# A change to a kernel

A Trainium2 kernel in raw Bass. Each change is traced through the code before it is run; then its result is given, and at the end why.

## The inputs

From the reference program:

~~~python
D_MODEL = 1024
BATCH = 1
SEQ = 256
DEPTH = 2
CTX_LEN = 256
GRID_W = 64
N_MOD = 6
CONV_DIM = 512
CONV_K = 31
MLA_HEADS = 8
Q_LORA = 384
KV_LORA = 256
QK_NOPE = 64
QK_ROPE = 32
V_HEAD = 64
QK_HEAD = QK_NOPE + QK_ROPE
AXIS_PAIRS = QK_ROPE // 4
ROPE_THETA = 10000.0
SOFTMAX_SCALE = 1.0 / math.sqrt(QK_HEAD)
Q_BLOCK = 128
GMLP_DIM = 512
GMLP_GROUPS = 8
GMLP_GROUP_DIM = GMLP_DIM // GMLP_GROUPS
CHUNK = 128
N_BRANCH = 3
COL_Q = 2 * CONV_DIM
COL_KV = COL_Q + Q_LORA
COL_KR = COL_KV + KV_LORA
COL_GM = COL_KR + QK_ROPE
COL_GATE = COL_GM + 2 * GMLP_DIM
IN_DIM = COL_GATE + N_BRANCH * D_MODEL
D_FF = 2816
N_EXPERTS = 8
TOP_K = 2
D_FF_EXPERT = 3584
MOE_BLOCK = 128
N_DENSE_LAYERS = (DEPTH + 1) // 2
N_MOE_LAYERS = DEPTH // 2
RMS_EPS = 1e-6
LN_EPS = 1e-5
kernel_name = "hybrid_conv_mla_gmlp_moe_dit"
~~~

The reference program's inputs, by name, type and shape:

~~~text
x: float32 [1, 256, 1024]
c: float32 [1, 1024]
ctx: float32 [1, 256, 1024]
c_ctx: float32 [1024]
w_mod: float32 [2, 1024, 6144]
b_mod: float32 [2, 6144]
norm_g: float32 [2, 4, 1024]
w_in: float32 [2, 1024, 5792]
b_gate: float32 [2, 3072]
conv_dw: float32 [2, 31, 512]
conv_db: float32 [2, 512]
conv_ln_g: float32 [2, 512]
conv_ln_b: float32 [2, 512]
w_conv_out: float32 [2, 512, 1024]
q_norm_g: float32 [2, 384]
w_uq: float32 [2, 384, 768]
kv_norm_g: float32 [2, 256]
w_ukv: float32 [2, 256, 1024]
w_attn_out: float32 [2, 512, 1024]
gmlp_ln_g: float32 [2, 512]
gmlp_ln_b: float32 [2, 512]
w_spatial: float32 [2, 8, 128, 128]
b_spatial: float32 [2, 8, 128]
w_gmlp_out: float32 [2, 512, 1024]
w_out: float32 [2, 1024, 1024]
ffn_w13: float32 [1, 1024, 5632]
ffn_w2: float32 [1, 2816, 1024]
router_w: float32 [1, 1024, 8]
moe_w13: float32 [1, 8, 1024, 7168]
moe_w2: float32 [1, 8, 3584, 1024]
~~~

## The kernel

This version passes the check below. Parts that the changes do not touch are left out, as marked.

~~~python
from contextlib import ExitStack
import numpy as np
import concourse.bass as bass
from concourse import mybir
F32 = mybir.dt.float32
F32R = mybir.dt.float32r
I32 = mybir.dt.int32
U32 = mybir.dt.uint32
ACT = mybir.ActivationFunctionType
ALU = mybir.AluOpType
AX = mybir.AxisListType
P = 128
D = 1024
KD = D // P
LAT = 256
TOK = 512
LAYERS = 2
# ... lines 18 to 31 left out
CH = 1024
RAW = 4
# ... lines 34 to 44 left out
NPAR = 0
# ... lines 46 to 49 left out
HN = FFE // 8
# ... lines 51 to 62 left out
EN = 12 * QUARTERS
ERAW = 6
# ... lines 65 to 81 stand in the diff
        for i in range(4):
            for s in ("cg", "ca"):
# ... lines 84 to 96 left out
        for f in range(8):
            for key, fed in [(("gate", L, f, b), [("gate", L, f, b)]) for b in range(3)] + [
# ... lines 99 to 106 stand in the diff
        if L == 0:
            k0 = 0
            for g, n in enumerate(FF_GROUPS):
                for k in range(k0, k0 + n):
# ... lines 111 to 121 stand in the diff
    return ({c: i for i, c in enumerate(chunks)}, {a: i for i, a in enumerate(accs)},
            {a: i for i, a in enumerate(parts)})
CHUNK, ACC, PART = plan()
# ... lines 125 to 131 left out
    def next(self, s, k=1):
        self.n[s] = self.n.get(s, 0) + k
        return self.n[s]
def build(nc, A, out):
    with ExitStack() as ctx:
        at = [16512]
        def place(name, shape, dt, where=None):
            size = 4 * int(np.prod(shape[1:]))
            if where is None:
                where = at[0]
                at[0] += (size + 31) // 32 * 32
            return nc.alloc_sbuf_tensor_at(name, shape, dt, offset=where)
        def sem(name):
            return ctx.enter_context(nc.semaphore(name))
        hres = place("hres", [P, KD, TOK], F32)
        par = [place(f"par{L}", [P, NPAR], F32) for L in range(LAYERS)]
# ... lines 148 to 154 stand in the diff
        rstd = place("rstd", [P, TOK], F32)
        rdiag = rstd[:, 0:2 * P].rearrange("p (t q) -> p t q", t=2)
# ... lines 157 to 161 left out
        negmax = place("negmax", [P, 2], F32)
# ... lines 163 to 170 stand in the diff
        wlo = [place(f"wlo{i}", [P, CH], F32R) for i in range(SPLIT)]
        ah = place("ah", [P, KD, TOK], F32R)
        al = place("al", [P, KD, TOK], F32R)
        u0 = at[0]
# ... lines 175 to 179 left out
        gm0 = at[0]
        gmh = place("gmh", [P, 4, TOK], F32R)
        gml = place("gml", [P, 4, TOK], F32R)
        at[0] = gm0
        cnh = place("cnh", [P, 5, TOK], F32R)
# ... lines 185 to 195 stand in the diff
        krt = place("krt", [P, 2, TOK], F32, w1 + 24576)
        kT = place("kT", [QK_HEAD, HEADS, TOK], F32, w1)
# ... lines 198 to 204 left out
        vtok = place("vtok", [P, 4, CONV], F32, w1 + 16384)
        sq4 = place("sq4", [P, 4, TOK], F32, w1 + 24576)
# ... lines 207 to 220 stand in the diff
        e_ftok = at[0]
# ... lines 222 to 243 left out
        before = [place(f"before{i}", [P, 16], F32) for i in range(2)]
        assert at[0] <= r0 + 4 * 4 * HN
        at[0] = r0
# ... lines 247 to 252 left out
        S = place("S", [P, 2, SLOTS], F32)
# ... lines 254 to 257 left out
        ids_f = place("ids_f", [P, BLOCKS], F32)
# ... lines 259 to 265 stand in the diff
        STAT, MISC = ps[2], ps[3]
        sc_bank = ps[4:6]
# ... lines 268 to 273 stand in the diff
        w_hi = sem("w_hi")
        w_lo = sem("w_lo")
        chunk_used = sem("chunk_used")
        part = sem("part")
# ... lines 278 to 284 stand in the diff
        mean_psum = sem("mean_psum")
        sumsq_psum = sem("sumsq_psum")
        ysq_used = sem("ysq_used")
        std_ready = sem("std_ready")
        rdiag_ready = sem("rdiag_ready")
        norm_t = sem("norm_t")
        x_hi = sem("x_hi")
# ... lines 292 to 342 left out
        def p_(L, name, i=0, n=1):
            c = PCOL[name] + i
            return par[L][:, c:c + n]
        def streams(n):
# ... lines 347 to 358 stand in the diff
            return (0, TOK) if t < 2 else (LAT, TOK)
# ... lines 360 to 385 stand in the diff
                        sp.dma_start(bsp[:], A["bsp"][L]).then_inc(layer_landed, 16)
            sp.wait_ge(chunk_used, total)
            sp.dma_start(iota[:], A["iota"]).then_inc(const_landed, 16)
            sp.dma_start(U[:], A["upper"]).then_inc(const_landed, 16)
            sp.dma_start(rw[:], A["rw"]).then_inc(const_landed, 16)
# ... lines 391 to 408 left out
            sp.wait_ge(e_lo, n_iter * EN + (EPRE + ERAW))
            for half in range(2):
                sp.wait_ge(fin_ready, KD // 2 * (half + 1))
# ... lines 412 to 417 stand in the diff
            def mm3(dst, wh, wl, xh, xl, first, last):
# ... lines 419 to 421 left out
            def weights(key):
                c = CHUNK[key]
                pe.wait_ge(w_lo, c + 1)
                return whi[c % SPLIT], wlo[c % SPLIT]
            def bank(key):
                a = ACC[key]
                if a >= 2:
                    pe.wait_ge(acc_free[a % 2], a // 2)
                return acc_bank[a % 2]
# ... lines 431 to 440 left out
            def stat_bank():
                if n.n.get(sumsq_psum):
                    pe.wait_ge(std_ready, n.n[sumsq_psum])
            def sum_squares(nk, src, ntok):
                stat_bank()
                for k in range(nk):
                    pe.wait_ge(sq_ready, n.next(sq_ready))
# ... lines 448 to 498 stand in the diff
                for t in ("kv1", "kr"):
# ... lines 500 to 555 left out
                def values(u):
# ... lines 557 to 562 left out
                    for i in range(nk):
                        mm = pe.matmul(o_bank[u % 2][64 * h:64 * h + 64, 0:P],
                                       V[:, lo // P + i, (2 * j + h) * VH:(2 * j + h + 1) * VH],
# ... lines 566 to 578 stand in the diff
                    column_tile(("gu", L, i), ah, al, KD, nq)
                    if i == 0:
                        stat_bank()
                        taken(pe, ("gv", L, 3))
                        for k in range(4):
                            mm = pe.matmul(STAT[:, 0:nq], ones[:], vT[:, k, 0:nq], start=(k == 0), stop=(k == 3))
                        mm.then_inc(mean_psum, 1)
# ... lines 586 to 611 left out
                xl_seen += 8
# ... lines 613 to 634 stand in the diff
                    column_tile(("out", L, f), mh, ml, KD, nq, wait_x=xw if f == 0 else None)
                    if f == 1:
                        stat_bank()
                    if f >= 1:
                        pe.wait_ge(sq_ready, n.next(sq_ready))
                        pe.matmul(STAT[:, 0:nq], ones[:], ysq[:, (f - 1) % 2, 0:nq], start=(f == 1), stop=False,
                                  skip_group_check=True).then_inc(ysq_used, 1)
                pe.wait_ge(sq_ready, n.next(sq_ready))
# ... lines 643 to 649 stand in the diff
                    k0 = 0
# ... lines 651 to 664 stand in the diff
                                pe.wait_ge(sq_ready, n.next(sq_ready))
                                pe.matmul(STAT[:], ones[:], fh[:, (f - 1) % 2, :], start=(f == 1), stop=False,
                                          skip_group_check=True).then_inc(ysq_used, 1)
# ... lines 668 to 781 left out
        def _(act):
            n = Counts()
            hi_done = [0]
            def round_to(c_last):
                while hi_done[0] <= min(c_last, len(CHUNK) - 1):
                    c = hi_done[0]
                    act.wait_ge(raw_landed[c % RAW], 16 * (c // RAW + 1))
                    if c >= SPLIT:
                        act.wait_ge(chunk_used, c - SPLIT + 1)
                    nc.scalar.copy(whi[c % SPLIT][:], raw[c % RAW][:]).then_inc(w_hi, 1)
                    hi_done[0] += 1
            def chain(ins):
                ins.then_inc(act_chain, 1)
                act.wait_ge(act_chain, n.next(act_chain))
            def await_acc(key, chunk=None):
                round_to(CHUNK[chunk or key] + 2)
                act.wait_ge(chunk_used, CHUNK[chunk or key] + 1)
                return acc_bank[ACC[key] % 2], acc_free[ACC[key] % 2]
# ... lines 800 to 803 left out
            def root(ntok, inv_n, which):
# ... lines 805 to 812 stand in the diff
                                             bias=modT[:, s, 24 * which + k:24 * which + k + 1]).then_inc(x_hi, 1)
# ... lines 814 to 851 stand in the diff
                    act.wait_ge(free, ACC[(name, L)] // 2 + 1)
                    nc.scalar.activation(sq5[:, t, 0:ntok], c32[:, t, 0:ntok], ACT.Square).then_inc(sq_ready, 1)
# ... lines 854 to 884 left out
                for t in range(4):
                    key = ("uv", L, t)
                    b, free = await_part(key, ("uv", L)) if t < 3 else await_acc(key, ("uv", L))
# ... lines 888 to 893 stand in the diff
                        if (h, t) == (0, 0):
                            for hh_ in range(2):
                                key = ("uq", L, j, hh_)
                                b, free = (await_acc if hh_ else await_part)(key, ("uq", L, j))
# ... lines 898 to 922 left out
                    if s >= 3:
                        u = s - 3
                        j, h, t = units[u]
# ... lines 926 to 931 stand in the diff
                for i in range(4):
                    b, free = await_acc(("gu", L, i))
# ... lines 934 to 953 left out
                for i in range(4):
                    act.wait_ge(sp_done, 4 * L + i + 1)
                    nc.scalar.copy(gmh[:, i, 0:nq], uT[:, i, 0:nq]).then_inc(x_hi, 1)
                for f in range(8):
                    for b_ in range(3):
# ... lines 959 to 966 stand in the diff
                            for i in range(4):
                                act.wait_ge(norm_t, n.next(norm_t))
                                nc.scalar.activation(vT[:, i, 0:nq], cacc[:, i, 0:nq], ACT.Silu,
                                                     bias=p_(L, "conv_ln_b", i),
# ... lines 971 to 979 stand in the diff
                for f in range(8):
                    b, free = await_acc(("out", L, f))
                    nc.scalar.copy(y16[:, f, 0:nq], b[:, 0:nq]).then_inc(free, 1)
# ... lines 983 to 988 left out
                for k in range(KD):
                    act.wait_ge(res_ready, n.next(res_ready))
# ... lines 991 to 996 stand in the diff
                        for i in range(ng):
                            k = k0 + i
                            b, free = await_acc(("fa", k))
# ... lines 1000 to 1013 stand in the diff
                                    act.wait_ge(ysq_used, n.next(ysq_used))
                                nc.scalar.activation(fh[:, f % 2, :], y16[:, f, :], ACT.Square).then_inc(sq_ready, 1)
# ... lines 1016 to 1093 left out
        def _(dve):
# ... lines 1095 to 1097 left out
            def rest_to(c_last):
                while lo_done[0] <= min(c_last, len(CHUNK) - 1):
                    c = lo_done[0]
                    dve.wait_ge(w_hi, c + 1)
                    dve.tensor_tensor(wlo[c % SPLIT][:], raw[c % RAW][:], whi[c % SPLIT][:].bitcast(F32),
                                      ALU.subtract).then_inc(w_lo, 1)
                    lo_done[0] += 1
            def chain(ins):
                ins.then_inc(dve_chain, 1)
                dve.wait_ge(dve_chain, n.next(dve_chain))
            def await_acc(key, chunk=None):
                rest_to(CHUNK[chunk or key] + 2)
                dve.wait_ge(chunk_used, CHUNK[chunk or key] + 1)
                return acc_bank[ACC[key] % 2], acc_free[ACC[key] % 2]
# ... lines 1112 to 1115 left out
            def invert(ntok):
                dve.wait_ge(std_ready, n.next(std_ready))
                chain(dve.reciprocal(rstd[:, 0:ntok], std[:, 0:ntok]))
# ... lines 1119 to 1127 stand in the diff
                                                     modc[:, 2 * which, s, k:k + 1], rstd[:, lo:hi],
                                                     ALU.mult, ALU.mult).then_inc(norm_t, 1)
                    if k and dst_l is not None:
                        for i, (lo, hi, s) in enumerate(sts):
                            dve.wait_ge(x_hi, n.next(x_hi))
                            ins = dve.scalar_tensor_tensor(
                                dst_l[:, k - 1, lo:hi], t16[:, k - 1, lo:hi],
                                modT[:, s, 24 * which + k - 1:24 * which + k],
                                dst_h[:, k - 1, lo:hi].bitcast(F32), ALU.add, ALU.subtract)
                            if i == len(sts) - 1:
                                ins.then_inc(x_lo, 1)
# ... lines 1139 to 1148 left out
            def taps(count):
                for _ in range(count):
# ... lines 1151 to 1160 left out
                    if t == 0:
                        ins = dve.tensor_scalar(acc, src, w, p_(L, "conv_db", i), ALU.mult, ALU.add)
                    else:
                        dve.wait_ge(tap_done[i], (TAPS - 1) * L + t)
# ... lines 1165 to 1172 stand in the diff
                for s in range(2):
                    for w in range(2):
                        scale, gate = slice(24 * w + 8, 24 * w + 16), slice(24 * w + 16, 24 * w + 24)
                        if lo <= scale.start < hi:
                            chain(dve.scalar_tensor_tensor(modc[:, 2 * w, s, :], modT[:, s, scale], 1.0,
                                                           p_(L, "norm_g", 16 * w, 8), ALU.add, ALU.mult))
# ... lines 1179 to 1205 stand in the diff
                dve.tensor_tensor(krt[64:96, 0, 0:LAT], krt[64:96, 0, 0:LAT], krt[64:96, 1, 0:LAT],
                                  ALU.add).then_inc(free, 1)
# ... lines 1208 to 1237 left out
                for s in range(len(units) + 4):
# ... lines 1239 to 1264 left out
                    if s >= 4:
                        u = s - 4
                        j, h, t = units[u]
                        dve.wait_ge(x_hi, n.next(x_hi))
                        rows = slice(64 * h, 64 * h + 64)
                        dve.tensor_tensor(ol[rows, j, t * P:(t + 1) * P], o_bank[u % 2][rows, 0:P],
                                          oh[rows, j, t * P:(t + 1) * P].bitcast(F32),
                                          ALU.subtract).then_inc(o_ready, 1)
                    taps(TAPS_UNIT[L])
                for i in range(4):
                    rest_to(CHUNK[("gv", L, i)] + 2)
                    taps(TAPS_GV)
                def centre(x):
                    chain(dve.tensor_scalar(rstd[:, 0:nq], STAT[:, 0:nq], 1.0 / CONV, None, ALU.mult))
                    for i in range(4):
                        dve.tensor_tensor(x[:, i, 0:nq], x[:, i, 0:nq], rstd[:, 0:nq], ALU.subtract).then_inc(sub_ready, 1)
# ... lines 1281 to 1314 left out
                for f in range(8):
# ... lines 1316 to 1331 left out
                    dve.tensor_tensor(m0, m0, gsig[:, 2, 0:nq], ALU.add).then_inc(norm_t, 1)
# ... lines 1333 to 1345 stand in the diff
                            k = k0 + i
                            rest_to(CHUNK[("fa", k)] + 2)
                            b, free = await_acc(("fg", k))
# ... lines 1349 to 1504 left out
def tiles(w):
    k, n = w.shape[0] // P, w.shape[1]
    w = w.reshape(k, P, n).transpose(1, 0, 2).reshape(P, k * n)
    if k * n < CH:
        w = np.concatenate([w, w[:, :CH - k * n]], axis=1)
    return w
def dense_chunk(a, key):
# ... lines 1512 to 1520 stand in the diff
        kr = w_in[L, :, COL_KR:COL_KR + 32]
        return tiles(np.concatenate([kr, kr, kr, kr[:, SWAP]], axis=1))
    if kind in ("ca", "cg", "gu", "gv"):
        c = {"ca": 0, "cg": CONV, "gu": COL_GM, "gv": COL_GM + CONV}[kind] + key[2] * P
        return tiles(w_in[L, :, c:c + P])
    if kind in ("uk", "uv"):
# ... lines 1527 to 1541 left out
    if kind in ("fa", "fg"):
# ... lines 1543 to 1550 left out
    for c, (kind, q, half, p) in enumerate(ECHUNKS):
# ... lines 1552 to 1557 left out
    row, col = (t // 64).astype(np.float32), (t % 64).astype(np.float32)
# ... lines 1559 to 1564 left out
def kernel(**inputs):
# ... lines 1566 to 1569 left out
    arrays = {
# ... lines 1571 to 1575 left out
        "ident": np.eye(P, dtype=np.float32),
# ... lines 1577 to 1583 stand in the diff
            LAYERS, 4, P, P).transpose(0, 2, 1, 3),
# ... lines 1585 to 1590 left out
    A = {k: nc.dram_tensor(f"in_{k}", v.shape, F32, kind="ExternalInput").ap() for k, v in arrays.items()}
# ... lines 1592 to 1595 left out
~~~

## The check

Each version is built for the chip and then run in the instruction-level simulator with its race detector on. The run must end, and the outputs must be finite and agree with the reference within bounds. A version can fail by a data race, a semaphore race, a deadlock, NaN or inf, wrong values, a read of memory that it has not written, or a refusal by the build. The simulator fills memory that was never written with NaN and refuses most reads of bytes that still belong to an earlier tile. The race detector takes semaphore waits and drains, with what follows from them, as order. Queue order serves between TensorE's matmuls and transposes, except in the row-tile case below; on another engine it does not order a compute instruction's write after an earlier compute instruction's read, whatever the distance. It also counts as data races, when nothing orders them, two engines on one PSUM bank and 32-partition quadrant, reads included; two matmuls from different row tiles of one tiling mode into one bank and quadrant; and two Pool instructions in which different Q7 cores both read or both write the same 16 partitions, the cores being counted from each operand's start partition. A wait on an engine's compute instruction covers its earlier compute instructions. Most reads of SBUF or PSUM bytes last written under another tensor's name are refused, padding included.

## Change 1, to the kernel above

~~~diff
--- before.py
+++ after.py
@@ -65,17 +65,15 @@
 ESPLIT = 6
 BLOCKS_MIN, BLOCKS_MAX = 4, 11
 BLOCKS = BLOCKS_MAX + 1
-MOD_FIRST = (4, 0)
+VECS = 6
+MOD_START = 2 * KD
+MOD_A = 3
+MOD_B = 8
+MODS = [(L, g, k) for L in range(LAYERS) for g in range(VECS) for k in range(KD)]
+MOD_COL = 256
 def plan():
     chunks, accs = [], []
-    between = {L: [("mod", L, n, kp) for n in range(MOD_FIRST[L], 12) for kp in range(4)] for L in range(LAYERS)}
-    def mod_between(L):
-        if between[L]:
-            chunks.append(between[L].pop(0))
     for L in range(LAYERS):
-        for n in range(MOD_FIRST[L]):
-            chunks += [("mod", L, n, kp) for kp in range(4)]
-            accs.append(("mod", L, n))
         for t in ("kv0", "kv1", "kr", "q0", "q1", "q2"):
             chunks.append((t, L))
             accs.append((t, L))
@@ -99,8 +97,6 @@
                     (("br", L, f), [("br", L, f, 0), ("br", L, f, 1)]), (("brg", L, f), [("br", L, f, 2)])]:
                 chunks.append(key)
                 accs += fed
-                if L == 0 and f:
-                    mod_between(0)
         for f in range(8):
             chunks.append(("out", L, f))
             accs.append(("out", L, f))
@@ -111,11 +107,9 @@
                     for s in ("fa", "fg"):
                         chunks.append((s, k))
                         accs.append((s, k))
-                        mod_between(1)
                 for f in range(8):
                     chunks.append(("f2", g, f))
                     accs.append(("f2", g, f))
-                    mod_between(1)
                 k0 += n
     parts = [a for a in accs if (a[0] in ("uk", "uv") and a[2] < 3) or (a[0] == "uq" and a[3] == 0)
              or (a[0] == "br" and a[3] == 0)]
@@ -148,7 +142,7 @@
         ident = place("ident", [P, P], F32)
         ones = place("ones", [P, P], F32)
         rope = place("rope", [P, LAT], F32)
-        sel2 = place("sel2", [4, 2], F32)
+        sel8 = place("sel8", [P, 8], F32)
         modT = place("modT", [P, 2, 48], F32)
         modc = place("modc", [P, 4, 2, 8], F32)
         eps = place("eps", [P, 2], F32)
@@ -163,8 +157,10 @@
         rsum = place("rsum", [P, 2], F32)
         rinv = place("rinv", [P, 2], F32)
         rowmax = place("rowmax", [P, 2], F32)
-        cs32 = place("cs32", [P, KD, 2], F32)
-        c4 = place("c4", [P, KD, 4], F32R)
+        moe_base = at[0]
+        cst = place("cst", [P, KD, 32], F32)
+        cs32 = place("cs32", [P, KD, 2], F32, at[0] + 1024)
+        modrow = [place(f"modrow{i}", [P, 256], F32) for i in range(2)]
         base = at[0]
         raw = [place(f"raw{i}", [P, CH], F32) for i in range(RAW)]
         whi = [place(f"whi{i}", [P, CH], F32R) for i in range(SPLIT)]
@@ -185,11 +181,13 @@
         cnl = place("cnl", [P, 5, TOK], F32R)
         w0 = at[0]
         t16 = place("t16", [P, KD, TOK], F32, w0)
-        modrow = [place(f"modrow{i}", [4, 512], F32, u0 + 20480 + 2048 * i) for i in range(2)]
-        modrow_g = [place(f"modrow_g{i}", [4, 512], F32, w0 + 34816 + 2048 * i) for i in range(2)]
+        mod_s = ([place(f"mod_s{i}", [P, CH], F32, u0 + 4096 * i) for i in range(13)]
+                 + [place(f"mod_s{i}", [P, CH], F32, w0 + 16384 + 4096 * (i - 13)) for i in range(13, MOD_START)])
+        mod_b = [place(f"mod_b{i}", [P, CH], F32, u0 + 20480 + 4096 * i) for i in range(MOD_B)]
         UPW = 4 * 2 * (LAT + 2 * PAD) * 4
         up = place("up", [P, 4, 2, LAT + 2 * PAD], F32, w0)
         w1 = w0 + (UPW + 31) // 32 * 32
+        mod_a = [place(f"mod_a{i}", [P, CH], F32, w) for i, w in enumerate((u0, u0 + 4096, w1 + 37888))]
         c32 = place("c32", [P, 5, TOK], F32, w1)
         sq5 = place("sq5", [P, 5, TOK], F32, w1 + 10240)
         csig = place("csig", [P, 2, TOK], F32, w1 + 20480)
@@ -207,14 +205,14 @@
         mh = place("mh", [P, KD, TOK], F32R, w0)
         ml = place("ml", [P, KD, TOK], F32R, w0 + 16384)
         gsig = place("gsig", [P, 3, TOK], F32, w1 + 32768)
-        msum = place("msum", [P, 2, TOK], F32, w1 + 38912)
+        msum = place("msum", [P, 2, TOK], F32, gm0 + 16384)
         y16 = place("y16", [P, KD, TOK], F32, u0)
         ysq = place("ysq", [P, 2, TOK], F32, u0 + 16384)
         hh = place("hh", [P, KD, TOK], F32R, w0)
         hl = place("hl", [P, KD, TOK], F32R, w0 + 16384)
         fsil = place("fsil", [P, 2, TOK], F32, w0 + 32768)
         fh = place("fh", [P, 2, TOK], F32, w0 + 36864)
-        at[0] = base
+        at[0] = moe_base
         eraw = [place(f"eraw{i}", [P, ECH], F32) for i in range(ERAW)]
         ehi = [place(f"ehi{i}", [P, ECH], F32R) for i in range(ESPLIT)]
         elo = [place(f"elo{i}", [P, ECH], F32R) for i in range(ESPLIT)]
@@ -259,7 +257,7 @@
         ids_i = place("ids_i", [P, BLOCKS], I32)
         niter_i = place("niter_i", [P, 1], I32)
         assert at[0] <= nc.sbuf_usable_end, at[0]
-        fT = place("fT", [P, KD, LAT], F32, base)
+        fT = place("fT", [P, KD, LAT], F32, moe_base)
         msq = place("msq", [P, D], F32, e_ftok)
         ps = [ctx.enter_context(nc.psum_tensor(f"bank{i}", [P, 512], F32)) for i in range(8)]
         acc_bank = ps[0:2]
@@ -268,6 +266,8 @@
         TB = ps[6]
         o_bank = (ps[7], ps[3])
         const_landed = sem("const_landed")
+        ones_landed = sem("ones_landed")
+        par_landed = sem("par_landed")
         xt_landed = sem("xt_landed")
         layer_landed = sem("layer_landed")
         raw_landed = [sem(f"raw_landed{i}") for i in range(RAW)]
@@ -278,7 +278,12 @@
         acc_free = [sem("acc_free0"), sem("acc_free1")]
         act_chain = sem("act_chain")
         dve_chain = sem("dve_chain")
+        c_landed = sem("c_landed")
         c_ready = sem("c_ready")
+        mods_landed = [sem(f"mods_landed{i}") for i in range(MOD_START)]
+        moda_landed = [sem(f"moda_landed{i}") for i in range(MOD_A)]
+        modb_landed = [sem(f"modb_landed{i}") for i in range(MOD_B)]
+        mod_used = sem("mod_used")
         modcol_done = sem("modcol_done")
         mod_rows = sem("mod_rows")
         sq_ready = sem("sq_ready")
@@ -347,12 +352,8 @@
             return [(0, LAT, 0)] + ([(LAT, TOK, 1)] if n == TOK else [])
         def live(L):
             return TOK if L < LAYERS - 1 else LAT
-        def row_buffer(L, g):
-            return (modrow_g if L == 0 and g >= MOD_FIRST[0] else modrow)[g % 2]
-        def rows_between():
-            rows = [(L, g) for L in range(LAYERS) for g in range(MOD_FIRST[L], 12)]
-            return {L: [(g, kp, rows.index((L, g))) for M, g in rows if M == L for kp in range(4)]
-                    for L in range(LAYERS)}
+        def mod_bank(v):
+            return STAT[:, v % 2 * 256:v % 2 * 256 + 256] if 2 <= v < VECS else sc_bank[v % 2][:, 0:256]
         UNITS = {L: [(j, h, t) for j in range(4) for h in range(2) for t in range(live(L) // P)]
                  for L in range(LAYERS)}
         def keys_of(t):
@@ -360,26 +361,29 @@
         def taken(eng, key):
             a = ACC[key]
             eng.wait_ge(acc_free[a % 2], a // 2 + 1)
-        n_const = 7
+        n_const = 2
         block = ctx.enter_context(nc.Block())
         @block.sync
         def _(sp):
-            sp.dma_start(cs32[:], A["cvec"]).then_inc(const_landed, 16)
-            sp.dma_start(ident[:], A["ident"]).then_inc(const_landed, 16)
-            sp.dma_start(ones[:], A["ones"]).then_inc(const_landed, 16)
-            sp.dma_start(rope[:], A["rope"]).then_inc(const_landed, 16)
-            sp.dma_start(sel2[:], A["sel2"]).then_inc(const_landed, 16)
-            for L in range(LAYERS):
-                sp.dma_start(par[L][:], A["par"][L]).then_inc(const_landed, 16)
+            sp.dma_start(cs32[:], A["cvec"]).then_inc(c_landed, 16)
+            sp.dma_start(sel8[:], A["sel8"]).then_inc(c_landed, 16)
+            sp.dma_start(hres[:], A["xT"]).then_inc(xt_landed, 16)
+            sp.dma_start(ones[:], A["ones"]).then_inc(ones_landed, 16)
+            for i in range(MOD_START):
+                sp.dma_start(mod_s[i][:], A["mod"][i]).then_inc(mods_landed[i], 16)
+                if i == KD:
+                    for L in range(LAYERS):
+                        sp.dma_start(par[L][:], A["par"][L]).then_inc(par_landed, 16)
             total = len(CHUNK)
             for c in range(total):
                 if c >= RAW:
                     sp.wait_ge(w_lo, c - RAW + 1)
                 sp.dma_start(raw[c % RAW][:], A["dense"][c]).then_inc(raw_landed[c % RAW], 16)
-                if c == RAW:
-                    sp.dma_start(hres[:], A["xT"]).then_inc(xt_landed, 16)
+                if c == RAW - 1:
+                    sp.dma_start(ident[:], A["ident"]).then_inc(const_landed, 16)
+                    sp.dma_start(rope[:], A["rope"]).then_inc(const_landed, 16)
                 for L in range(LAYERS):
-                    if c == CHUNK[("mod", L, 2, 0)]:
+                    if c == CHUNK[("q0", L)]:
                         if L:
                             sp.wait_ge(sp_done, 4 * L)
                         sp.dma_start(wsT[:], A["wsT"][L]).then_inc(layer_landed, 16)
@@ -412,6 +416,18 @@
                 ks = slice(KD // 2 * half, KD // 2 * (half + 1))
                 sp.dma_start(out[:, ks, :], hres[:, ks, 0:LAT]).then_inc(out_landed, 16)
             sp.wait_ge(out_landed, 32)
+        @block.gpsimd
+        def _(pool):
+            for i in range((VECS - 2) * KD):
+                pool.wait_ge(mod_used, MOD_START + max(i - MOD_A + 1, 0))
+                pool.dma_start(mod_a[i % MOD_A][:], A["mod"][MOD_START + i]).then_inc(moda_landed[i % MOD_A], 16)
+            pool.wait_ge(chunk_used, CHUNK[("brg", 0, 7)] + 1)
+            for i in range(VECS * KD):
+                if i == MOD_B - 1:
+                    pool.wait_ge(chunk_used, CHUNK[("out", 0, 0)] + 1)
+                if i >= MOD_B:
+                    pool.wait_ge(mod_used, VECS * KD + i - MOD_B + 1)
+                pool.dma_start(mod_b[i % MOD_B][:], A["mod"][VECS * KD + i]).then_inc(modb_landed[i % MOD_B], 16)
         @block.tensor
         def _(pe):
             n = Counts()
@@ -448,51 +464,61 @@
                     mm = pe.matmul(STAT[:, 0:ntok], ones[:], src(k), start=(k == 0), stop=(k == nk - 1))
                 mm.then_inc(sumsq_psum, 1)
                 n.next(sumsq_psum)
-            def mod_product(L, g, kp, b):
-                wh, wl = weights(("mod", L, g, kp))
-                for kk in range(2):
-                    pe.matmul(b[0:4, :], c4[:, 2 * kp + kk, :], wh[:, kk * 512:kk * 512 + 512],
-                              start=(kp + kk == 0), stop=False, skip_group_check=True)
-                    mm = pe.matmul(b[0:4, :], c4[:, 2 * kp + kk, :], wl[:, kk * 512:kk * 512 + 512],
-                                   start=False, stop=(kp == 3 and kk == 1), skip_group_check=True)
-                mm.then_inc(chunk_used, 1)
-            def turn_rows(L, g):
+            mod_next = [0]
+            def mod_chunk():
+                i = mod_next[0]
+                mod_next[0] += 1
+                v, k = i // KD, i % KD
+                if i < MOD_START:
+                    pe.wait_ge(mods_landed[i], 16)
+                    w = mod_s[i]
+                elif i < VECS * KD:
+                    pe.wait_ge(moda_landed[(i - MOD_START) % MOD_A], 16 * ((i - MOD_START) // MOD_A + 1))
+                    w = mod_a[(i - MOD_START) % MOD_A]
+                else:
+                    pe.wait_ge(modb_landed[(i - VECS * KD) % MOD_B], 16 * ((i - VECS * KD) // MOD_B + 1))
+                    w = mod_b[(i - VECS * KD) % MOD_B]
+                if k == 0 and v >= 2:
+                    pe.wait_ge(mod_rows, v - 1)
+                b = mod_bank(v)
                 for j in range(4):
-                    m = 4 * g + j
-                    mm = pe.matmul(MISC[:, 2 * m:2 * m + 2], row_buffer(L, g)[:, j * P:(j + 1) * P],
-                                   sel2[:], start=True, stop=True, skip_group_check=True)
+                    mm = pe.matmul(b[32 * j:32 * j + 32, :], cst[:, k, :], w[:, 256 * j:256 * j + 256],
+                                   start=(k == 0), stop=(k == KD - 1), skip_group_check=True)
+                mm.then_inc(mod_used, 1)
+            def turn_rows(v):
+                pe.wait_ge(mod_rows, v + 1)
+                for h in range(2):
+                    c0 = MOD_COL + 16 * (v % VECS) + 8 * h
+                    mm = pe.matmul(MISC[:, c0:c0 + 8], modrow[v % 2][:, h * P:(h + 1) * P], sel8[:],
+                                   start=True, stop=True, skip_group_check=True)
                 mm.then_inc(modcol_done, 1)
-            mod_left = rows_between()
-            def mod_between(L):
-                if not mod_left[L]:
-                    return
-                g, kp, row = mod_left[L].pop(0)
-                if kp == 0 and row >= 2:
-                    pe.wait_ge(mod_rows, row - 1)
-                mod_product(L, g, kp, sc_bank[g % 2])
-                if kp == 3 and g > MOD_FIRST[L]:
-                    pe.wait_ge(mod_rows, row)
-                    turn_rows(L, g - 1)
-            pe.wait_ge(const_landed, 16 * n_const)
-            pe.wait_ge(c_ready, 1)
+            pe.wait_ge(c_ready, 2)
             xl_seen = 0
             for L in range(LAYERS):
                 nq = live(L)
                 if L == 0:
-                    for g in range(MOD_FIRST[0] + 1):
-                        if g == 2:
+                    for v in range(2):
+                        for k in range(KD):
+                            mod_chunk()
+                        if v == 0:
+                            pe.wait_ge(ones_landed, 16)
                             sum_squares(KD, lambda k: t16[:, k, :], TOK)
-                        if g < MOD_FIRST[0]:
-                            b = bank(("mod", L, g))
-                            for kp in range(4):
-                                mod_product(L, g, kp, b)
-                        if g >= 1:
-                            taken(pe, ("mod", L, g - 1))
-                            turn_rows(L, g - 1)
+                            turn_rows(0)
+                    turn_rows(1)
                 else:
-                    pe.wait_ge(mod_rows, 24 - MOD_FIRST[0])
-                    turn_rows(L, 11)
-                    sum_squares(KD, lambda k: t16[:, k, :], TOK)
+                    for k in range(KD):
+                        mod_chunk()
+                    stat_bank()
+                    for k in range(KD):
+                        pe.wait_ge(sq_ready, n.next(sq_ready))
+                        mm = pe.matmul(STAT[:], ones[:], t16[:, k, :], start=(k == 0), stop=(k == KD - 1),
+                                       skip_group_check=True)
+                        if k == KD - 1:
+                            mm.then_inc(sumsq_psum, 1)
+                        mod_chunk()
+                    n.next(sumsq_psum)
+                    turn_rows(2 * VECS - 2)
+                    turn_rows(2 * VECS - 1)
                 xw = [xl_seen + k + 1 for k in range(KD)]
                 xl_seen += KD
                 column_tile(("kv0", L), ah, al, KD, TOK, wait_x=xw)
@@ -566,13 +592,20 @@
                                        pT[:, u % 2, i * P:(i + 1) * P], start=(i == 0), stop=(i == nk - 1))
                     mm.then_inc(o_psum, 1)
                 base_u = 0 if L == 0 else len(UNITS[0])
+                stat_bank()
                 for s in range(len(units) + 3):
                     if s < len(units):
                         scores(s)
+                    if L == 0 and s < (VECS - 2) * KD:
+                        mod_chunk()
                     if 2 <= s <= len(units) + 1:
                         turn(s - 2)
                     if s >= 3:
                         values(s - 3)
+                    if L == 0 and s >= KD + 2 and (s - 2) % KD == 0:
+                        turn_rows(1 + (s - 2) // KD)
+                if L == 0:
+                    pe.wait_ge(const_landed, 16 * n_const)
                 for i in range(4):
                     column_tile(("gv", L, i), ah, al, KD, nq)
                 for i in range(4):
@@ -613,22 +646,13 @@
                 for f in range(8):
                     for b_ in range(3):
                         column_tile(("gate", L, f, b_), ah, al, KD, nq)
-                        if L == 0 and f:
-                            mod_between(0)
                         if (f, b_) == (0, 0):
                             sum_squares(4, lambda k: sq4[:, k, 0:nq], nq)
                     if f == 0:
                         pe.wait_ge(x_lo, xl_seen)
                     column_tile(("br", L, f), uch, ucl, 4, nq, acc=("br", L, f, 0), signal=part)
                     column_tile(("br", L, f), oh, ol, 4, nq, off=512, acc=("br", L, f, 1))
-                    if L == 0 and f:
-                        mod_between(0)
                     column_tile(("brg", L, f), gmh, gml, 4, nq, acc=("br", L, f, 2))
-                    if L == 0 and f:
-                        mod_between(0)
-                if L == 0:
-                    pe.wait_ge(mod_rows, 12 - MOD_FIRST[0])
-                    turn_rows(L, 11)
                 xw = [xl_seen + k + 1 for k in range(KD)]
                 xl_seen += KD
                 for f in range(8):
@@ -643,7 +667,22 @@
                 pe.matmul(STAT[:, 0:nq], ones[:], ysq[:, 1, 0:nq], start=False, stop=True,
                           skip_group_check=True).then_inc(sumsq_psum, 1)
                 n.next(sumsq_psum)
-                sum_squares(KD, lambda k: t16[:, k, 0:nq], nq)
+                if L == 0:
+                    for k in range(KD):
+                        mod_chunk()
+                    stat_bank()
+                    for k in range(KD):
+                        pe.wait_ge(sq_ready, n.next(sq_ready))
+                        mm = pe.matmul(STAT[:], ones[:], t16[:, k, :], start=(k == 0), stop=(k == KD - 1),
+                                       skip_group_check=True)
+                        if k == KD - 1:
+                            mm.then_inc(sumsq_psum, 1)
+                        mod_chunk()
+                    n.next(sumsq_psum)
+                    turn_rows(VECS)
+                    turn_rows(VECS + 1)
+                else:
+                    sum_squares(KD, lambda k: t16[:, k, 0:nq], nq)
                 if L == 0:
                     xw = [xl_seen + k + 1 for k in range(KD)]
                     xl_seen += KD
@@ -651,14 +690,15 @@
                     for g, ng in enumerate(FF_GROUPS):
                         for k in range(k0, k0 + ng):
                             column_tile(("fa", k), ah, al, KD, TOK, wait_x=xw if k == 0 else None)
-                            mod_between(1)
                             column_tile(("fg", k), ah, al, KD, TOK)
-                            mod_between(1)
+                            if k < 2 * KD:
+                                mod_chunk()
+                            if k in (KD + 2, 2 * KD + 2):
+                                turn_rows(VECS + 1 + k // KD)
                         xw2 = [xl_seen + i + 1 for i in range(ng)]
                         xl_seen += ng
                         for f in range(8):
                             column_tile(("f2", g, f), hh, hl, ng, TOK, wait_x=xw2 if f == 0 else None)
-                            mod_between(1)
                             if g == 2 and f == 1:
                                 stat_bank()
                             if g == 2 and f >= 1:
@@ -805,8 +845,10 @@
                 act.wait_ge(sumsq_psum, n.next(sumsq_psum))
                 nc.scalar.activation(std[:, 0:ntok], STAT[:, 0:ntok], ACT.Sqrt, bias=eps[:, which:which + 1],
                                      scale=inv_n).then_inc(std_ready, 1)
-            def affine_hi(which, ntok, dst):
+            def affine_hi(which, ntok, dst, chunks_at=()):
                 for k in range(KD):
+                    if k in chunks_at:
+                        round_to(hi_done[0])
                     for lo, hi, s in streams(ntok):
                         act.wait_ge(norm_t, n.next(norm_t))
                         nc.scalar.activation(dst[:, k, lo:hi], t16[:, k, lo:hi], ACT.Identity,
@@ -814,38 +856,32 @@
             def pre_squares():
                 for k in range(KD):
                     nc.scalar.activation(t16[:, k, :], hres[:, k, :], ACT.Square).then_inc(sq_ready, 1)
-            mod_left = rows_between()
-            def mod_between(L):
-                if not mod_left[L]:
-                    return
-                g, kp, row = mod_left[L].pop(0)
-                c = CHUNK[("mod", L, g, kp)]
-                round_to(c + 2)
-                if kp == 3:
-                    act.wait_ge(chunk_used, c + 1)
-                    act.wait_ge(modcol_done, 12 * L + g - 1)
-                    nc.scalar.copy(row_buffer(L, g)[:], sc_bank[g % 2][0:4, :]).then_inc(mod_rows, 1)
-            act.wait_ge(const_landed, 16 * n_const)
-            chain(nc.scalar.activation(cs32[:], cs32[:], ACT.Silu))
-            nc.scalar.copy(c4[:, :, 0:2], cs32[:]).then_inc(x_hi, 1)
-            round_to(1)
+            def copy_rows(v):
+                act.wait_ge(mod_used, KD * (v + 1))
+                if v >= 2:
+                    act.wait_ge(modcol_done, v - 1)
+                nc.scalar.copy(modrow[v % 2][:], mod_bank(v)).then_inc(mod_rows, 1)
+            act.wait_ge(c_landed, 32)
+            act.wait_ge(c_ready, 1)
+            nc.scalar.activation(cst[:, :, 0:2], cs32[:], ACT.Silu).then_inc(c_ready, 1)
             for L in range(LAYERS):
                 nq = live(L)
-                for g in range(MOD_FIRST[L]):
-                    if g == 2:
-                        act.wait_ge(xt_landed, 16)
-                        pre_squares()
-                    for kp in range(4):
-                        round_to(CHUNK[("mod", L, g, kp)] + 2)
-                    b, free = await_acc(("mod", L, g), ("mod", L, g, 3))
-                    if g >= 2:
-                        act.wait_ge(modcol_done, g - 1)
-                    nc.scalar.copy(modrow[g % 2][:], b[0:4, :]).then_inc(free, 1)
-                if L:
+                if L == 0:
+                    act.wait_ge(xt_landed, 16)
+                    pre_squares()
+                    copy_rows(0)
+                    root(TOK, 1.0 / D, 0)
+                    copy_rows(1)
+                    act.wait_ge(par_landed, 32)
+                    round_to(0)
+                    affine_hi(0, TOK, ah, (3, 6))
+                else:
                     act.wait_ge(res_ready, n.next(res_ready, KD))
                     pre_squares()
-                root(TOK, 1.0 / D, 0)
-                affine_hi(0, TOK, ah)
+                    root(TOK, 1.0 / D, 0)
+                    copy_rows(2 * VECS - 2)
+                    copy_rows(2 * VECS - 1)
+                    affine_hi(0, TOK, ah)
                 def low_rank(t, name, ntok):
                     b, free = await_acc((name, L))
                     nc.scalar.copy(c32[:, t, 0:ntok], b[:, 0:ntok]).then_inc(free, 1)
@@ -888,6 +924,8 @@
                     nc.scalar.copy(V[:, t, :], b[:]).then_inc(free, 1)
                 units = UNITS[L]
                 base_u = 0 if L == 0 else len(UNITS[0])
+                if L == 0:
+                    act.wait_ge(const_landed, 16 * n_const)
                 for s in range(len(units) + 3):
                     if s < len(units):
                         j, h, t = units[s]
@@ -926,6 +964,8 @@
                         act.wait_ge(o_psum, base_u + u + 1)
                         nc.scalar.copy(oh[64 * h:64 * h + 64, j, t * P:(t + 1) * P],
                                        o_bank[u % 2][64 * h:64 * h + 64, 0:P]).then_inc(x_hi, 1)
+                    if L == 0 and s >= KD and s % KD == 0:
+                        copy_rows(1 + s // KD)
                 for i in range(4):
                     b, free = await_acc(("gv", L, i))
                     nc.scalar.activation(vT[:, i, 0:nq], b[:, 0:nq], ACT.Gelu_apprx_tanh).then_inc(free, 1)
@@ -959,8 +999,6 @@
                         b, free = await_acc(("gate", L, f, b_))
                         nc.scalar.activation(gsig[:, b_, 0:nq], b[:, 0:nq], ACT.Sigmoid,
                                              bias=p_(L, "b_gate", 8 * b_ + f)).then_inc(free, 1)
-                        if L == 0 and f:
-                            mod_between(0)
                         if (f, b_) == (0, 0):
                             root(nq, 1.0 / CONV, 1)
                         if (f, b_) == (0, 1):
@@ -971,9 +1009,6 @@
                                                      scale=p_(L, "conv_ln_g", i)).then_inc(vt_ready, 1)
                                 act.wait_ge(vt_ready, 8 * L + 4 + i + 1)
                                 nc.scalar.copy(uch[:, i, 0:nq], vT[:, i, 0:nq]).then_inc(x_hi, 1)
-                    if L == 0 and f:
-                        mod_between(0)
-                        mod_between(0)
                     round_to(CHUNK[("brg", L, f)] + 2)
                     act.wait_ge(norm_t, n.next(norm_t))
                     nc.scalar.copy(mh[:, f, 0:nq], msum[:, f % 2, 0:nq]).then_inc(x_hi, 1)
@@ -991,6 +1026,8 @@
                     nc.scalar.activation(t16[:, k, 0:nq], hres[:, k, 0:nq], ACT.Square).then_inc(sq_ready, 1)
                 root(nq, 1.0 / D, 0)
                 if L == 0:
+                    copy_rows(VECS)
+                    copy_rows(VECS + 1)
                     affine_hi(1, TOK, ah)
                     k0 = 0
                     for g, ng in enumerate(FF_GROUPS):
@@ -1000,14 +1037,13 @@
                             if k >= 2:
                                 taken(act, ("fg", k - 2))
                             nc.scalar.activation(fsil[:, k % 2, :], b[:], ACT.Silu).then_inc(free, 1)
-                            mod_between(1)
                             round_to(CHUNK[("fg", k)] + 2)
                             taken(act, ("fg", k))
                             nc.scalar.copy(hh[:, i, :], fh[:, k % 2, :]).then_inc(x_hi, 1)
-                            mod_between(1)
+                            if k in (KD, 2 * KD):
+                                copy_rows(VECS + 1 + k // KD)
                         for f in range(8):
                             b, free = await_acc(("f2", g, f))
-                            mod_between(1)
                             if g == 2:
                                 act.wait_ge(free, ACC[("f2", g, f)] // 2 + 1)
                                 if f >= 2:
@@ -1119,9 +1155,11 @@
             def lo_of(dst, x, hi_part):
                 dve.wait_ge(x_hi, n.next(x_hi))
                 dve.tensor_tensor(dst, x, hi_part.bitcast(F32), ALU.subtract).then_inc(x_lo, 1)
-            def modulated(which, ntok, dst_h, dst_l):
+            def modulated(which, ntok, dst_h, dst_l, chunks_at=()):
                 sts = streams(ntok)
                 for k in range(KD + 1):
+                    if k in chunks_at:
+                        rest_to(lo_done[0])
                     if k < KD:
                         for lo, hi, s in sts:
                             dve.scalar_tensor_tensor(t16[:, k, lo:hi], hres[:, k, lo:hi],
@@ -1165,8 +1203,8 @@
                         ins = dve.scalar_tensor_tensor(acc, src, w, acc, ALU.mult, ALU.add)
                     ins.then_inc(tap_done[i] if t < TAPS - 1 else conv_sum, 1)
             def modulation(L, lo, hi):
-                dve.wait_ge(modcol_done, 12 * L + hi // 4)
-                cols = MISC[:, 0:96].rearrange("p (m s) -> p s m", s=2)
+                dve.wait_ge(modcol_done, VECS * L + hi // 8)
+                cols = MISC[:, MOD_COL:MOD_COL + 96].rearrange("p (m s) -> p s m", s=2)
                 for s in range(2):
                     chain(dve.tensor_tensor(modT[:, s, lo:hi], cols[:, s, lo:hi], p_(L, "b_mod", lo, hi - lo),
                                             ALU.add))
@@ -1179,27 +1217,24 @@
                         if lo <= gate.start < hi:
                             chain(dve.tensor_tensor(modc[:, 2 * w + 1, s, :], modT[:, s, gate],
                                                     p_(L, "norm_g", 16 * w + 8, 8), ALU.mult))
-            dve.wait_ge(const_landed, 16 * n_const)
+            dve.memset(cst[:], 0.0).then_inc(c_ready, 1)
             chain(dve.memset(eps[:, 0:1], RMS_EPS))
             chain(dve.memset(eps[:, 1:2], LN_EPS))
-            dve.wait_ge(x_hi, n.next(x_hi))
-            dve.tensor_tensor(c4[:, :, 2:4], cs32[:], c4[:, :, 0:2].bitcast(F32), ALU.subtract).then_inc(c_ready, 1)
-            rest_to(1)
             for L in range(LAYERS):
                 nq = live(L)
-                for g in range(MOD_FIRST[L]):
-                    for kp in range(4):
-                        rest_to(CHUNK[("mod", L, g, kp)] + 2)
-                modulation(L, 0, 16 if L == 0 else 48)
                 invert(TOK)
                 if L == 0:
+                    dve.wait_ge(par_landed, 32)
+                    modulation(0, 0, 16)
                     dve.wait_ge(xt_landed, 16)
-                modulated(0, TOK, ah, al)
+                modulated(0, TOK, ah, al, (2, 5, 8) if L == 0 else ())
                 chain(dve.memset(up[:, :, :, 0:PAD], 0.0))
                 chain(dve.memset(up[:, :, :, PAD + LAT:], 0.0))
                 for t in ("kv0", "kv1"):
                     rest_to(CHUNK[(t, L)] + 2)
                 b, free = await_acc(("kr", L))
+                if L == 0:
+                    dve.wait_ge(const_landed, 16 * n_const)
                 dve.wait_ge(sig_ready, n.next(sig_ready))
                 chain(dve.tensor_tensor(krt[64:96, 1, 0:LAT], b[96:128, 0:LAT], rope[96:128, :], ALU.mult))
                 chain(dve.tensor_tensor(krt[64:96, 0, 0:LAT], b[64:96, 0:LAT], rope[64:96, :], ALU.mult))
@@ -1333,13 +1368,14 @@
                     lo_of(ml[:, f, 0:nq], m0, mh[:, f, 0:nq])
                 for f in range(8):
                     rest_to(CHUNK[("out", L, f)] + 2)
-                    if L == 0 and f == 0:
+                    if f == 0:
                         modulation(L, 16, 48)
                 invert(nq)
                 residual(0, nq, y16)
                 invert(nq)
                 if L == 0:
                     modulated(1, TOK, ah, al)
+                    modulation(1, 0, 16)
                     k0 = 0
                     for g, ng in enumerate(FF_GROUPS):
                         for i in range(ng):
@@ -1512,9 +1548,6 @@
     kind, L = key[0], key[1]
     w_in = a["w_in"]
     col = {"kv0": COL_KV, "kv1": COL_KV + P, "q0": COL_Q, "q1": COL_Q + P, "q2": COL_Q + 2 * P}
-    if kind == "mod":
-        _, _, g, kp = key
-        return tiles(a["w_mod"][L, kp * 256:(kp + 1) * 256, g * 512:(g + 1) * 512])
     if kind in col:
         return tiles(w_in[L, :, col[kind]:col[kind] + P])
     if kind == "kr":
@@ -1577,7 +1610,8 @@
         "ones": np.ones((P, P), np.float32),
         "upper": np.triu(np.ones((P, P), np.float32), 1),
         "iota": np.tile(np.arange(SLOTS, dtype=np.float32), (P, 1)),
-        "sel2": np.tile(np.eye(2, dtype=np.float32), (2, 1)),
+        "sel8": np.stack([np.arange(P) == 32 * (i // 2) + i % 2 for i in range(8)], axis=1).astype(np.float32),
+        "mod": a["w_mod"].reshape(LAYERS, KD, P, VECS, 2, 4, P).transpose(0, 3, 1, 2, 5, 4, 6).reshape(-1, P, CH),
         "rope": rotations(),
         "wsT": a["w_spatial"].transpose(0, 3, 1, 2),
         "bsp": np.repeat(a["b_spatial"].reshape(LAYERS, 4, 2, 1, P), 64, axis=3).reshape(
~~~

### Trace

1. The hunks in order:
- Constants and `plan()`: the "mod" chunks and accumulators leave CHUNK and ACC. VECS=6, MOD_START=16, MOD_A=3, MOD_B=8, MOD_COL=256.
- Placements: `sel8`, `cst`, `cs32`, `modrow`, `mod_s`, `mod_a`, `mod_b`; `msum` moves to gm0+16384; the MoE buffers start at `moe_base`.
- Semaphores: `ones_landed`, `par_landed`, `c_landed`, three DMA families with one semaphore per slot, and `mod_used`.
- `mod_bank(v)`: halves of STAT (ps[2]) for v=2..5, otherwise sc_bank (ps[4], ps[5]).
- SP: new load order. Pool: a new block streaming `mod_a` and `mod_b`.
- PE: `mod_chunk`, `turn_rows` into MISC (ps[3]) from column 256, called at the start, in layer 0 attention, after the residual, in the FFN and in layer 1.
- ACT: `copy_rows`, `affine_hi` with chunk rounding. DVE: memset of `cst`, new `modulation` columns and places.
- Host: `sel8`, the `mod` array, and the "mod" kind removed.

2. Start-up. `dve.memset(cst[:], 0.0).then_inc(c_ready, 1)`; ACT waits for c_landed 32 and c_ready 1, then writes `cst[:, :, 0:2]` and increments c_ready to 2. PE waits for 2. The two increments are ordered by ACT's wait. The other 30 columns are zero, so each product fills 32 partitions and every row of the bank is written before `copy_rows` reads it. No unwritten bytes there.

3. `cs32` lies 1024 bytes past the end of `cst`, which is the start of `modrow[1]`. Does `copy_rows(1)` overwrite it too early? It waits for mod_used 16; those products follow PE's `c_ready` 2, which the Silu reading `cs32` raises. That order closes it.

4. Legality of `pe.matmul(b[32 * j:32 * j + 32, :], cst[:, k, :], w[:, 256 * j:256 * j + 256], ...)`: K=128, M=32, N=256, output start partitions 0, 32, 64, 96. These are column tiles with row position 0. The Trainium skill on TensorE allows output starts at 0/32/64/96, and its PSUM page allows different column tiles into one bank. `sel8` is [128, 8] against a [128, 128] block of `modrow`, giving [128, 8]. Legal.

5. Columns. `c0 = 256 + 16*(v%6) + 8*h`; the last is 256+80+8=344, ending at 352. `modulation` reads 256 to 352 as 48 pairs. For L=0, hi=16 the wait is 2; hi=48 gives 6; for L=1, hi=16 gives 8 and hi=48 gives 12. Calls of `turn_rows`: v=0,1 at the start, 2..5 in attention, 6,7 after the residual, 8,9 in the FFN at k=10 and k=18, 10,11 in layer 1. Counts agree.

6. Slot reuse. `mod_a`: i=0,1,2 wait for mod_used 16 (max(...,0)=0 for i≤2), and i=3 waits for 17, freeing slot 0. The last, i=31, waits for 45. `mod_b`: i=8 waits for 49, freeing slot 0. Slot 7 covers u0+49152 to u0+53248. The start of gm0 is in lines left out, so its overlap with `msum` cannot be totalled; the wait for `("out", 0, 0)` before i=7 is the protection offered. Each slot has its own semaphore, so DMA completions do not mix.

7. Attention, STAT. Is the half of STAT for v=3 written while v=2 is copied? With 32 units, PE issues chunk i=16+s at trip s: v=2 on s=0..7, v=3 on s=8..15. ACT runs `copy_rows(2)` at the end of its trip 8, waiting for mod_used 24. At trip 8 ACT first waits `o_psum` ≥ base_u+6, which PE raises in `values(5)` after chunk 24, so chunk 24 is ordered before the copy. Chunk 25 at PE trip 9 has k=1 and no wait on mod_rows; it writes STAT columns 256:512 while the copy may read columns 0:256 of the same bank. Only a wait inside `scores(9)`, left out, could order it. Left as a strong suspicion.

8. Attention, MISC. `STAT, MISC = ps[2], ps[3]` and `o_bank = (ps[7], ps[3])`: MISC is o_bank[1]. Does `turn_rows` meet a reader of an attention output? PE calls it when `s >= KD + 2 and (s - 2) % KD == 0`: s=10, 18, 26, 34, for v=2, 3, 4, 5. Immediately before, the same trip ran `values(s - 3)`: u=7, 15, 23, 31. All are odd, so all use ps[3].

9. Trip s=10 by hand. `values(7)` ends with `mm.then_inc(o_psum, 1)`, raising it to 8. Then `turn_rows(2)` waits `pe.wait_ge(mod_rows, v + 1)`, that is 3, and writes MISC columns 288:304 over all 128 partitions. The third mod_rows increment comes from `copy_rows(2)` at the end of ACT trip 8.
 ACT at its trip 10 has u=7, j=0, h=1, t=3: `act.wait_ge(o_psum, base_u + u + 1)`, then it reads `o_bank[u % 2][64 * h:64 * h + 64, 0:P]`, partitions 64..127 of ps[3].
 That read comes after `values(7)` and two ACT trips after the mod_rows increment that PE awaits. Nothing between `values(7)` and `turn_rows(2)` makes PE wait for it.

10. Could left-out lines order this pair? The omitted waits of `values` stand before its matmuls, and ACT's read waits for the last of those matmuls, so no wait inside `values(7)` can cover that read. The printed tail of trip 10 goes directly to `turn_rows`, whose only wait is mod_rows. ACT's `x_hi` increment from the copy is not awaited there. DVE's read of the same o_bank for `ol` happens still later, after that `x_hi`, so it is exposed too.

11. Do disjoint columns (288:304 against 0:128) excuse it? The Trainium skill on PSUM says any two engines on the same bank and 32-partition quadrant collide, even at different addresses. Quadrants 2 and 3 are shared here. The fault is certain on the ordering graph and repeats at s=18, 26 and 34.

12. Remaining places, briefly. In the FFN, `copy_rows(8)` reads sc_bank[0] while v=9 writes sc_bank[1], different banks. `turn_rows` after the residual follows attention, so no o_bank read is near. The first group of `const_landed` falls to two loads: DVE waits for 32 before `rope`, and PE, whose first use of `ident` is in lines left out, waits for it after attention while ACT waits for it before units.

13. Weighing: the MISC/o_bank[1] conflict at trip 10 is certain from printed lines; the STAT conflict at chunk 25 precedes it in program order but depends on unseen waits in `scores`. Both are PSUM bank conflicts between engines. No build refusal, deadlock or unwritten read was found ahead of them. The forecast is a data race reported by the detector.

Verdict before the run: it fails with a data race (chance of passing: 4 in 100).

### Result

The version failed with a data race.

~~~text
RaceCondition: Single-core race (core 0)
READ(eps_58) without proper synchronization with prior op WRITE(eps_58) which is DVE instruction #2, but this READ is only synchronized with DVE instructions through #1.
Prior Instruction I-11987 : DVE Memset out=[dt.float32@eps_58_set:[[2, 128], [1, 1]]] mode=Const constant=897988541  update:S[dve_chain]++1
Current Instruction I-9492 : ACT Activation wait:S[sumsq_psum]>=1 out=[dt.float32@std_60_set:[[512, 128], [1, 512]]] in=[dt.float32@bank2_set:[[512, 128], [1, 512]], dt.float32@eps_58_set:[[2, 128], [1, 1]], 0.0009765625, 0] func=ActivationFunctionType.Sqrt  update:S[std_ready]++1
~~~

## Trying a fix

The message names ACT's Sqrt in `root`, waiting for `sumsq_psum` 1 and reading `eps`, and DVE instruction #2, the RMS_EPS memset. ACT is ordered after DVE only through #1, the `cst` memset: `act.wait_ge(c_ready, 1)` counts that one. The change put this memset ahead of both `eps` memsets and removed the later `c_ready` increment that had covered them. A repair must put both `eps` writes before the counted increment; moving the `cst` memset last needs no new wait.

Two PSUM pairs from the trace also need order. Steps 9 to 11: `turn_rows` must precede `values`, after `o_ready` for the previous use of ps[3]. Step 7: the second chunk of v=3..5 can wait for the preceding row copy; with the copy and the chunk where they stand, waiting at k=0 would deadlock through `o_psum`.

~~~diff
--- before.py
+++ after.py
@@ -481,4 +481,6 @@
                 if k == 0 and v >= 2:
                     pe.wait_ge(mod_rows, v - 1)
+                if k == 1 and 3 <= v < VECS:
+                    pe.wait_ge(mod_rows, v)
                 b = mod_bank(v)
                 for j in range(4):
@@ -601,8 +603,9 @@
                     if 2 <= s <= len(units) + 1:
                         turn(s - 2)
+                    if L == 0 and s >= KD + 2 and (s - 2) % KD == 0:
+                        pe.wait_ge(o_ready, s - 4)
+                        turn_rows(1 + (s - 2) // KD)
                     if s >= 3:
                         values(s - 3)
-                    if L == 0 and s >= KD + 2 and (s - 2) % KD == 0:
-                        turn_rows(1 + (s - 2) // KD)
                 if L == 0:
                     pe.wait_ge(const_landed, 16 * n_const)
@@ -1218,7 +1221,7 @@
                             chain(dve.tensor_tensor(modc[:, 2 * w + 1, s, :], modT[:, s, gate],
                                                     p_(L, "norm_g", 16 * w + 8, 8), ALU.mult))
-            dve.memset(cst[:], 0.0).then_inc(c_ready, 1)
             chain(dve.memset(eps[:, 0:1], RMS_EPS))
             chain(dve.memset(eps[:, 1:2], LN_EPS))
+            dve.memset(cst[:], 0.0).then_inc(c_ready, 1)
             for L in range(LAYERS):
                 nq = live(L)
~~~

The `c_ready` wait now covers both `eps` writes. At trip 10, `o_ready` 6 closes the reads of unit 5 in ps[3], and unit 7 is signalled only after `turn_rows`. Chunk 25 follows the copy of v=2, while chunk 24 precedes it through `o_psum`. The new waits point to earlier trips, so a deadlock is unlikely, though the left-out softmax waits matter. Overlaps of `mod_a` or `mod_b` with left-out placements remain the main risk. Chance of passing: 66 in 100.

The patched version passed the check.

The pass confirms that the three edits together remove the `eps` race; it was not run on a chip. The `cst` move cures it. The `mod_rows` and `o_ready` waits were not tested alone, and the first guesses that `scores` gives no such order. That a repair must put both `eps` writes before the counted `c_ready` increment is too strong: an ACT wait for `dve_chain` 2 before the first `root` would order them too. "`turn_rows` must precede `values`" is too strong: a later trip, after `o_ready` for that unit, would also serve.

## Why change 1 failed

The deciding rule is the check's: a wait on an engine's compute instruction covers that instruction and its earlier compute instructions, not those issued behind it. The `dve_chain` increments are awaited by DVE alone. Before the change, PE waited for the `c4` subtraction's `c_ready` ahead of the sums, so `sumsq_psum` carried the order of both memsets to ACT.

On a chip the read is unordered too: the Trainium skill says that engines synchronise only through semaphores. In practice the Sqrt follows the xT load and the squares, so a stale eps is possible but improbable; not run.

The trace in hindsight. Step 13 reached the outcome by a wrong cause: the reported race is on `eps`, not a PSUM bank, and it comes at the first `root`, long before attention. Step 2 followed `c_ready` but asked only about `cst`, not about the memsets issued behind it. Recounted: the wait values of step 6, MISC columns 288:304 and u=7 hold. Steps 9 to 11 found a second bank conflict from printed lines, which the message does not test. Step 7's STAT suspicion rested on left-out lines of `scores`. The patched version orders both places, but no run tested either alone, so its pass does not show that either would have been reported.

To carry over. When a change moves a semaphore increment to an earlier instruction of an engine, list the writes that used to precede it and check that each later reader on another engine still has a wait, its own or one that reaches it through another engine, that covers them.
